# A change to a kernel

A Trainium2 kernel in Tile. Each change is traced through the code before it is run; then its result is given, and at the end why.

## The inputs

From the reference program:

~~~python
D_MODEL = 1024
BATCH = 1
SEQ = 512
DEPTH = 1
HEAD_DIM = 64
RWKV_HEADS = 8
RWKV_WIDTH = RWKV_HEADS * HEAD_DIM
ATT_Q_HEADS = 8
ATT_KV_HEADS = 2
ATT_GROUP = ATT_Q_HEADS // ATT_KV_HEADS
ATT_WIDTH = ATT_Q_HEADS * HEAD_DIM
KV_WIDTH = ATT_KV_HEADS * HEAD_DIM
WINDOW = 128
BLOCK = 128
DECAY_LORA = 32
ICLR_LORA = 32
GATE_LORA = 96
D_FF = 2816
N_BRANCH = 2
RMS_EPS = 1e-6
GN_EPS = 64e-5
RWKV_COLS = 3 * RWKV_WIDTH + DECAY_LORA + ICLR_LORA + GATE_LORA
ATT_COLS = ATT_WIDTH + 2 * KV_WIDTH
GATE_COLS = N_BRANCH * D_MODEL
IN_COLS = RWKV_COLS + ATT_COLS + GATE_COLS
kernel_name = "rwkv7_swa_sink_macaron_hybrid"
_first_inputs = setup_inputs
_narrow_inputs = setup_inputs
~~~

## The kernel

This version passes the check below. Parts that the changes do not touch are left out, as marked.

~~~python
from contextlib import ExitStack, contextmanager
import concourse.bass as bass
import concourse.tile as tile
from concourse import mybir
from concourse._compat import with_exitstack
from concourse.masks import make_identity
F32 = mybir.dt.float32
F32R = mybir.dt.float32r
U8 = mybir.dt.uint8
AF = mybir.ActivationFunctionType
ALU = mybir.AluOpType
AX = mybir.AxisListType
P = 128
T = 512
RW = 512
D = 1024
KT = D // P
DFF = 2816
FT = DFF // P
HALVES = ((0, 12), (12, 10))
HD = 64
C = 64
NCH = T // C
NB = T // P
DECAY = 0.6065306597126334
RMS_EPS = 1e-6
GN_EPS = 64e-5
NEG = -1.0e30
TINY = 1.0e-24
COL_R, COL_K, COL_V, COL_L = 0, 512, 1024, 1536
COL_Q, COL_AK, COL_AV, COL_GR, COL_GA = 1696, 2208, 2336, 2464, 3488
WU = 512
WB = {"a": (4, 4, 4), "b": (3, 3, 3)}
ORDER = ("f0 k0 q0 f1 w0 q1 a0 f2 w1 q2 a1 f3 w2 q3 a2 w3 a3 " + " ".join(f"g{c}" for c in range(16))).split()
class InOrder:
    def __init__(self, tc, engine):
        self.tc, self.engine = tc, engine
    def __getattr__(self, name):
        f = getattr(self.engine, name)
        return lambda *a, **k: self.tc.keep_in_program_order(f(*a, **k))
@with_exitstack
def hybrid_layer_kernel(
    ctx: ExitStack,
    tc: tile.TileContext,
# ... lines 45 to 52 left out
):
    nc = tc.nc
    v, s, g, pe, dma = nc.vector, nc.scalar, nc.gpsimd, nc.tensor, nc.sync
    ALLP = slice(0, P)
    const = ctx.enter_context(tc.tile_pool(name="const", bufs=1))
    big = ctx.enter_context(tc.tile_pool(name="big", bufs=1))
    wpool = ctx.enter_context(tc.tile_pool(name="wpool", bufs=4))
    gp = ctx.enter_context(tc.tile_pool(name="gp", bufs=1))
    dram = ctx.enter_context(tc.tile_pool(name="dram", bufs=1, space=bass.MemoryType.DRAM))
    cur = {}
    ps = ctx.enter_context(tc.tile_pool(name="ps", bufs=4, space=bass.MemoryType.PSUM))
    def debug(name, ap):
        if dbg is not None and name in dbg:
            dma.dma_start(out=dbg[name], in_=ap)
    BUFS = {"g": 8, "t": 4, "hl": 4, "sm": 2, "fs": 2, "pt": 2, "AR": 2, "UV": 2, "GT": 2, "AF": 3, "GI": 1,
            "bv": 2, "qn": 2, "S": 3, "tb": 2, "gt": 1, "xt": 4, "P1": 1, "rq": 2, "rd": 2, "Z": 2, "YT": 2, "h": 24, "mg": 32, "o": 1}
    def slot(tag="g", shape=(P, T), dtype=F32, name=None):
        pool = gp if tag in ("g", "t", "hl", "sm", "fs", "gt") else cur["p"]
        return pool.tile(list(shape), dtype, tag=tag, name=name or tag, bufs=BUFS.get(tag, 1))
    @contextmanager
    def phase(name):
        with tc.tile_pool(name=name, bufs=1) as p_:
            cur["p"] = p_
            yield
    def psmm(st="a"):
        return ps.tile([P, T], F32, tag="mm" + st, name="mm", bufs=1)
    def pssm(st="a"):
        return ps.tile([P, T], F32, tag="sm" + st, name="sm", bufs=3)
    def load_raw(src, nk, nc_, st):
        raw = wpool.tile([P, WU], F32, tag="wr" + st, name="wr", bufs=WB[st][0])
        dma.dma_start(out=raw[:, :nk * nc_].rearrange("p (k c) -> p k c", c=nc_), in_=src)
        return raw
    def split_w(raw, nk, nc_, st):
        n = nk * nc_
        nb = WB[st]
        hi = wpool.tile([P, WU], F32R, tag="wh" + st, name="wh", bufs=nb[1])
        lo = wpool.tile([P, WU], F32R, tag="wl" + st, name="wl", bufs=nb[2])
        s.copy(out=hi[:, :n], in_=raw[:, :n])
        v.tensor_tensor(out=lo[:, :n], in0=raw[:, :n], in1=hi[:, :n].bitcast(F32), op=ALU.subtract)
        return (hi[:, :n].rearrange("p (k c) -> p k c", c=nc_),
                lo[:, :n].rearrange("p (k c) -> p k c", c=nc_))
    def load_cols(w, c0, ncols, k0=0, k1=KT, st="a", raws=None):
        r = []
        view = None if raws else w.rearrange("(k p) c -> p k c", p=P)
        step = WU // ncols
        for k in range(k0, k1, step):
            n = min(step, k1 - k)
            raw = raws.pop(0) if raws else load_raw(view[:, k:k + n, c0:c0 + ncols], n, ncols, st)
            hi, lo = split_w(raw, n, ncols, st)
            r += [(hi[:, i, :], lo[:, i, :]) for i in range(n)]
        return r
    def mm3(acc, lhs, rhs, first=True, last=True):
        n = len(lhs)
        for k in range(n):
            (ah, al), (bh, bl) = lhs[k], rhs[k]
            pe.matmul(acc, lhsT=ah, rhs=bh, start=(first and k == 0), stop=False)
            pe.matmul(acc, lhsT=ah, rhs=bl, start=False, stop=False)
            pe.matmul(acc, lhsT=al, rhs=bh, start=False, stop=(last and k == n - 1))
    def split(src, hi, lo):
        s.copy(out=hi, in_=src)
        v.tensor_tensor(out=lo, in0=src, in1=hi.bitcast(F32), op=ALU.subtract)
    ident = const.tile([P, P], F32, name="ident")
    make_identity(nc, ident)
    ones = const.tile([P, P], F32, name="ones")
    g.memset(ones, 1.0)
    bones = const.tile([P, P], F32, name="bones")
# ... lines 119 to 121 left out
    eps_rms = const.tile([P, 1], F32, name="eps_rms")
# ... lines 123 to 127 left out
    dma.dma_start(out=fn1[0:KT, :], in_=ffn1_norm[0].rearrange("(n p) -> n p", p=P))
    xtok = []
    first = {}
    def load_x(j):
        t_ = slot("xt", (P, NB, 2 * P))
        dma.dma_start(out=t_, in_=xv[:, :, j * 2 * P:(j + 1) * 2 * P])
        xtok.append(t_)
    def load_first(which, w, u, st):
        view = w.rearrange("(k p) c -> p k c", p=P)
        first.setdefault(which, []).append(load_raw(view[:, 4 * u:4 * u + 4, 0:P], 4, P, st))
# ... lines 138 to 147 left out
    fn1c = const.tile([P, KT], F32, name="fn1c")
    v.tensor_copy(out=fn1c, in_=vps[:, 0:KT])
    xT = [slot("g", name="xT") for k in range(KT)]
    x1d = dram.tile([D, T], F32, name="x1d")
    xh = [big.tile([P, T], F32R, name=f"xh{k}") for k in range(KT)]
    xl = [big.tile([P, T], F32R, name=f"xl{k}") for k in range(KT)]
    xhl = list(zip(xh, xl))
    rs = big.tile([P, T], F32, name="rs")
    def gain_split(k, src, gcol):
        a = s.activation(xh[k], src, AF.Copy, scale=gcol)
        return a, v.scalar_tensor_tensor(out=xl[k], in0=src, scalar=gcol, in1=xh[k].bitcast(F32),
                                         op0=ALU.mult, op1=ALU.subtract)
    ssq_acc = {}
    def ssq_add(k, src, e=None):
        sq = slot("t")
        s.activation(sq, src, AF.Square)
        if k == 0:
            ssq_acc["t"] = sq
        else:
            o = slot("t")
            e = e or (v if k in (1, 3, 5, 7) else g)
            e.tensor_tensor(out=o, in0=ssq_acc["t"], in1=sq, op=ALU.add)
            ssq_acc["t"] = o
    def newton(var, y0, o, tag="t", add=None):
        t_ = slot(tag)
        s.activation(t_, y0, AF.Square)
        if add is None:
            v.tensor_tensor(out=t_, in0=var, in1=t_, op=ALU.mult)
        else:
            v.scalar_tensor_tensor(out=t_, in0=var, scalar=add, in1=t_, op0=ALU.add, op1=ALU.mult)
        v.scalar_tensor_tensor(out=o, in0=t_, scalar=-3.0, in1=y0, op0=ALU.add, op1=ALU.mult)
    def rs_finish():
        p_ = pssm()
        pe.matmul(p_, lhsT=ones, rhs=ssq_acc["t"], start=True, stop=True)
        var = slot("t")
        s.activation(var, p_, AF.Identity, scale=1.0 / D, bias=eps_rms)
        y0 = slot("t")
        s.activation(y0, var, AF.Abs_reciprocal_sqrt)
        m_ = slot("t")
        newton(var, y0, m_)
        v.tensor_scalar(out=rs, in0=m_, scalar1=-0.5, scalar2=None, op0=ALU.mult)
# ... lines 189 to 191 left out
    def first_split(j):
        wgu[j] += load_cols(None, 0, P, 0, 4, st="ab"[j], raws=first["gu"[j]])
    def first_mm(k):
        for j in (0, 1):
            mm3(pgu[j], wgu[j][k:k + 1], xhl[k:k + 1], first=(k == 0), last=(k + 1 == KT))
    for k in range(KT):
        p_ = psmm("ab"[k % 2])
# ... lines 199 to 220 left out
    cen = const.tile([P, HD], F32, name="cen")
# ... lines 222 to 224 left out
    gmask = const.tile([P, 3, C], F32, name="gmask")
# ... lines 226 to 231 left out
    mcur = const.tile([P, P], F32, name="mcur")
# ... lines 233 to 235 left out
    pprev = const.tile([P, P], U8, name="pprev")
# ... lines 237 to 241 left out
    negs = const.tile([P, 1], F32, name="negs")
    g.memset(negs, NEG)
    smask = const.tile([P, NCH, C], F32, name="smask")
    g.memset(smask, 1.0)
    g.memset(smask[:, :, 0:1], 0.0)
    ctiny = const.tile([P, 1], F32, name="ctiny")
    g.memset(ctiny, -TINY)
    ctiny2 = const.tile([P, 1], F32, name="ctiny2")
    g.memset(ctiny2, TINY)
    eps_gn = const.tile([P, 1], F32, name="eps_gn")
# ... lines 252 to 256 left out
    def add_rows(name, ap, n):
        nonlocal pos
        g.dma_start(out=vin[pos:pos + n, 0:ap.shape[-1]], in_=ap)
        rows[name] = pos
        pos += n
# ... lines 262 to 274 left out
    NV = pos
    def ffn_h(wg, wu, f0, nf, ahead=None):
        hh = []
        for f in range(f0, f0 + nf):
# ... lines 279 to 297 left out
    for hi_, (f0, nf) in enumerate(HALVES):
        hh = ffn_h(ffn1_w_gate[0], ffn1_w_up[0], f0, nf, [pgu, nextw] if hi_ == 0 else None)
        if hi_ == 0:
# ... lines 301 to 303 left out
            vec = const.tile([P, NV], F32, name="vec")
            v.tensor_copy(out=vec, in_=vps[:, 0:NV])
            def col(name, i=0):
                return vec[:, rows[name] + i:rows[name] + i + 1]
            mu0 = rows["mu"]
            omu = const.tile([P, 14], F32, name="omu")
            v.tensor_scalar(out=omu, in0=vec[:, mu0:mu0 + 14], scalar1=-1.0, scalar2=1.0, op0=ALU.mult, op1=ALU.add)
            hkk = const.tile([P, 4], F32, name="hkk")
            v.tensor_scalar(out=hkk, in0=vec[:, rows["k_k"]:rows["k_k"] + 4], scalar1=0.5, scalar2=None, op0=ALU.mult)
            omka = const.tile([P, 4], F32, name="omka")
            v.tensor_scalar(out=omka, in0=vec[:, rows["k_a"]:rows["k_a"] + 4], scalar1=-1.0, scalar2=1.0,
                            op0=ALU.mult, op1=ALU.add)
            hlnw = const.tile([P, 4], F32, name="hlnw")
            v.tensor_scalar(out=hlnw, in0=vec[:, rows["ln_w"]:rows["ln_w"] + 4], scalar1=-0.5, scalar2=None, op0=ALU.mult)
            qkg = const.tile([P, 2], F32, name="qkg")
            v.tensor_tensor(out=qkg[:, 0:1], in0=col("qn"), in1=col("kn"), op=ALU.mult)
            v.tensor_scalar(out=qkg[:, 1:2], in0=qkg[:, 0:1], scalar1=-0.5 * HD ** -0.5, scalar2=None, op0=ALU.mult)
            sink = const.tile([P, 8], F32, name="sink")
# ... lines 322 to 336 left out
    win = w_in[0]
    def evac_shift(p_, mi, o, n=P):
        pt = slot("pt", (P, T + 4))
        g.memset(pt[:, 0:1], 0.0)
        v.tensor_tensor(out=pt[:n, 1:T + 1], in0=p_[:n], in1=rs[:n], op=ALU.mult)
        s.activation(o[:n], pt[:n, 1:T + 1], AF.Copy, scale=omu[:n, mi:mi + 1])
        v.scalar_tensor_tensor(out=o[:n], in0=pt[:n, 0:T], scalar=vec[:n, mu0 + mi:mu0 + mi + 1],
                               in1=o[:n], op0=ALU.mult, op1=ALU.add)
        return o
    mix1 = phase("mix1")
# ... lines 347 to 359 left out
    lod = dram.tile([3, RW, T], F32, name="lod")
    lw = load_cols(win, COL_L, 192)
    p0 = pssm()
    mm3(p0, [(a[:, 0:P], b[:, 0:P]) for a, b in lw], xhl)
    evac_shift(p0, 12, l0, HD)
    p1 = pssm("b")
    mm3(p1, [(a[:, HD:HD + P], b[:, HD:HD + P]) for a, b in lw], xhl)
    evac_shift(p1, 13, l1, 96)
    s.activation(l0[0:32], l0[0:32], AF.Tanh)
    s.activation(l1[0:96], l1[0:96], AF.Sigmoid)
    for i in range(4):
        cs = slice(i * P, (i + 1) * P)
        for kind, (w_, l_, k0, k1) in enumerate(((wlo, l0, 0, 32), (wlo, l0, 32, 64), (glo, l1, 0, 96))):
            pz = pssm()
            pe.matmul(pz, lhsT=w_[k0:k1, cs], rhs=l_[k0:k1], start=True, stop=True)
            o = slot("g")
            if kind == 2:
                s.copy(out=o, in_=pz)
            else:
                s.activation(o, pz, AF.Sigmoid, bias=col(("w0", "a0")[kind], i))
            dma.dma_start(out=lod[kind, cs, :], in_=o)
    ARs = [slot("AR", (P, NCH, 3, C)) for i in (0, 1)]
    for a_ in ARs:
        for h in (0, 1):
            hs = slice(h * HD, (h + 1) * HD)
            g.tensor_copy(out=a_[hs, :, 2, :],
                          in_=ident[hs, hs].unsqueeze(1).broadcast_to([HD, NCH, C]))
# ... lines 387 to 389 left out
    def lod_load(kind, i):
        o = slot("g")
        dma.dma_start(out=o, in_=lod[kind, i * P:(i + 1) * P, :])
        return o
    yd_ = dram.tile([D, T], F32, name="yd_")
    def prep(i, km, rm, vm):
        sg = lod_load(0, i)
        av = lod_load(1, i)
        AR = ARs[i % 2]
# ... lines 399 to 411 left out
        s.activation(E3, dc, AF.Exp, scale=DECAY)
        q = slot("hl", (P, NCH), name="qn")
        v.tensor_tensor(out=q[:, 0:NCH - 1], in0=eM[:, 1:NCH], in1=c3(E2)[:, 0:NCH - 1, C - 1], op=ALU.mult)
        sq = slot("t")
        s.activation(sq, km, AF.Square, scale=col("k_k", i))
        pss = pssm()
        pe.matmul(pss, lhsT=bones, rhs=sq, start=True, stop=True)
        var = slot("t")
        s.activation(var, pss, AF.Relu, bias=ctiny)
        y0 = slot("t")
        s.activation(y0, var, AF.Abs_reciprocal_sqrt, bias=ctiny2)
        m_ = slot("t")
        newton(var, y0, m_, add=TINY)
        nkk = slot("t")
        v.scalar_tensor_tensor(out=nkk, in0=km, scalar=hkk[:, i:i + 1], in1=m_, op0=ALU.mult, op1=ALU.mult)
        v.tensor_tensor(out=AR[:, :, 0, :], in0=c3(nkk), in1=c3(E1), op=ALU.mult)
        BK = slot("BK", (P, NCH, 3, C))
        v.scalar_tensor_tensor(out=nkk, in0=nkk, scalar=-1.0, in1=av, op0=ALU.mult, op1=ALU.mult)
        v.tensor_tensor(out=BK[:, :, 1, :], in0=c3(nkk), in1=c3(E3), op=ALU.mult)
        s.activation(av, av, AF.Identity, scale=col("k_a", i), bias=omka[:, i:i + 1])
        v.tensor_tensor(out=km, in0=km, in1=av, op=ALU.mult)
        v.tensor_tensor(out=BK[:, :, 0, :], in0=c3(km), in1=c3(E3), op=ALU.mult)
        s.copy(out=BK[:, :, 2, :], in_=BK[:, :, 0, :])
        v.tensor_tensor(out=AR[:, :, 1, :], in0=c3(rm), in1=c3(E2), op=ALU.mult)
        v.scalar_tensor_tensor(out=rm, in0=rm, scalar=col("r_k", i), in1=km, op0=ALU.mult, op1=ALU.mult)
        pb = pssm()
        pe.matmul(pb, lhsT=bones, rhs=rm, start=True, stop=True)
        bv = slot("bv")
        v.tensor_tensor(out=bv, in0=pb, in1=vm, op=ALU.mult)
        GT = slot("GT", (P, NCH, 2, 192))
        gm = gmask.rearrange("p a c -> p (a c)").unsqueeze(1).broadcast_to([P, 2, 192])
        for n in range(0, NCH, 2):
            for h, lo_ in ((0, 1), (1, 0)):
                hs = slice(h * HD, (h + 1) * HD)
                pg = pssm()[:, 0:384].rearrange("p (m c) -> p m c", m=2)
                for m in (0, 1):
                    pe.matmul(pg[:, m, :], lhsT=BK[hs, n + m, lo_:lo_ + 2, :], rhs=AR[hs, n + m, :, :],
                              start=True, stop=True)
                v.tensor_tensor(out=GT[:, n:n + 2, h, :], in0=pg, in1=gm, op=ALU.mult)
        pvv = pssm()
        for n in range(NCH):
            ns = slice(n * C, (n + 1) * C)
            pe.matmul(pvv[HD:P, ns], lhsT=vm[0:HD, ns], rhs=cen[0:HD, :], start=True, stop=True)
            pe.matmul(pvv[0:HD, ns], lhsT=vm[HD:P, ns], rhs=cen[HD:P, :], start=True, stop=True)
        UV = slot("UV", (P, NCH, 2, C))
        s.copy(out=UV[HD:P, :, 0, :], in_=c3(pvv)[HD:P])
        v.tensor_copy(out=UV[0:HD, :, 1, :], in_=c3(pvv)[0:HD])
        return dict(AR=AR, GT=GT, UV=UV, q=q, bv=bv)
    def blocks(t, b, i, j):
        base = t[:, i * b:(i + 1) * b, j * b:(j + 1) * b]
        ap = [list(q_) for q_ in base.ap]
        return bass.AP(tensor=base.tensor, offset=base.offset, ap=[ap[0], [2 * b * 17, 8 // b], ap[1], ap[2]])
    def bmm(o, a_, b_, pr, n, b):
        pv_ = pr[:, 0:n * b ** 3].rearrange("p (m s c u) -> p m s c u", m=n, s=b, c=b)
        sh = [HD, b, b, b]
        for m in range(n):
            v.tensor_tensor(out=pv_[:, m], in0=a_[:, m].unsqueeze(2).broadcast_to(sh),
                            in1=b_[:, m].rearrange("p u c -> p c u").unsqueeze(1).broadcast_to(sh), op=ALU.mult)
        v.tensor_reduce(out=o, in_=pv_, axis=AX.X, op=ALU.add)
    def solve(st):
        GT = st["GT"]
        GI = slot("GI", (P, NCH, C))
        g.memset(GI, 0.0)
        U = slot("U", (HD, 16, 16))
        Y = slot("Y", (HD, 16, 16))
        Yf = Y.rearrange("p s u -> p (s u)")
        Uf = U.rearrange("p s u -> p (s u)")
        g.memset(Y, 0.0)
        g.memset(Yf[:, 0:256:17], 1.0)
        ud = dram.tile([2, HD, NCH, HD], F32, name="ud", bufs=2)
        yd = dram.tile([HD, 16, 16], F32, name="yd", bufs=2)
        for h in (0, 1):
            dma.dma_start(out=ud[h], in_=GT[h * HD:(h + 1) * HD, :, h, 0:HD])
        bl = [(h, d) for h in (0, 1) for d in range(4)]
        for h, d in bl:
            p0 = h * 32 + d * 8
            dma.dma_start(out=U[p0:p0 + 8],
                          in_=ud[h, d * 16:(d + 1) * 16, :, d * 16:(d + 1) * 16].rearrange("s n u -> n s u"))
        v.tensor_copy(out=Yf[:, 1:256:34], in_=Uf[:, 1:256:34])
        for b in (2, 4, 8):
            pr = slot("pr", (HD, 512))
            V = slot("V", (HD, 64))[:, 0:8 * b].rearrange("p (m s c) -> p m s c", s=b, c=b)
            bmm(V, blocks(Y, b, 0, 0), blocks(U, b, 0, 1), pr, 8 // b, b)
            bmm(blocks(Y, b, 0, 1), V, blocks(Y, b, 1, 1), pr, 8 // b, b)
        dma.dma_start(out=yd, in_=Y)
        for h, d in bl:
            p0 = h * 32 + d * 8
            r0 = h * HD + d * 16
            dma.dma_start(out=GI[r0:r0 + 16, :, d * 16:(d + 1) * 16], in_=yd[p0:p0 + 8].rearrange("n s c -> s n c"))
        st["GI"] = GI
    def wkv(i, st):
        AR, GT, UV, GI, q = st["AR"], st["GT"], st["UV"], st["GI"], st["q"]
        HS = (slice(0, HD), slice(HD, P))
        OS = (slice(HD, P), slice(0, HD))
        YT = slot("YT", (P, NCH, C))
        v.transpose(YT, GI)
        half = lambda t, j: t.rearrange("p n (d e c) -> p n d e c", d=2, e=2)[:, :, :, j, :]
        YTh, GIh, P1 = half(YT, 0), half(GI, 1), P1s[0]
        p1 = pssm()[:, 0:256].rearrange("p (n d c) -> p n d c", d=2, c=16)
        for n in range(NCH):
            for h in (0, 1):
                pe.matmul(p1[HS[h], n], lhsT=GT[HS[h], n, h, 0:C], rhs=YTh[HS[h], n], start=True, stop=True)
        P1h = half(P1, 0)
        for d in (0, 1):
            s.copy(out=P1h[:, :, d, :], in_=p1[:, :, d, :])
        p2 = pssm()[:, 0:256].rearrange("p (n d c) -> p n d c", d=2, c=16)
        for n in range(NCH):
            for h in (0, 1):
                pe.matmul(p2[HS[h], n], lhsT=P1[HS[h], n, :], rhs=GIh[HS[h], n], start=True, stop=True)
        v.tensor_tensor(out=GIh, in0=p2, in1=GIh, op=ALU.add)
        Y1T = slot("YT")
        Y1Tv = Y1T[:, 0:256].rearrange("p (n c) -> p n c", c=32)
        v.transpose(Y1Tv[0:32], GI[0:32, :, 0:32])
        v.transpose(Y1Tv[64:96], GI[64:96, :, 0:32])
        p1 = pssm()
        for n in range(NCH):
            for h in (0, 1):
                r0 = h * HD
                pe.matmul(p1[r0:r0 + HD, n * 32:(n + 1) * 32], lhsT=GT[r0:r0 + 32, n, h, 0:64],
                          rhs=Y1Tv[r0:r0 + 32, n, :], start=True, stop=True)
        P1 = slot("YT")
        s.copy(out=P1[:, 0:256], in_=p1[:, 0:256])
        p2 = pssm()
        for n in range(NCH):
            for h in (0, 1):
                r0 = h * HD
                pe.matmul(p2[r0:r0 + 32, n * 32:(n + 1) * 32], lhsT=P1[r0 + 32:r0 + HD, n * 32:(n + 1) * 32],
                          rhs=GI[r0 + 32:r0 + HD, n, 32:64], start=True, stop=True)
        p2v = p2[:, 0:256].rearrange("p (n c) -> p n c", c=32)
        v.tensor_copy(out=GI[0:32, :, 32:64], in_=p2v[0:32])
        s.copy(out=GI[64:96, :, 32:64], in_=p2v[64:96])
        Ah = slot("t")
        Ahv = Ah.rearrange("p (n c) -> p n c", c=C)
        AWs = [slot("AF", (P, 4, 2, C), name="AW") for _ in (0, 1)]
        pw = pssm().rearrange("p (n c) -> p n c", c=C)
        for n in range(NCH):
            for h in (0, 1):
                pe.matmul(pw[HS[h], n, :], lhsT=AR[HS[h], n, 0, :], rhs=ident[HS[h], HS[h]], start=True, stop=True)
        for m in (0, 1):
            s.copy(out=AWs[m][:, :, 0, :], in_=pw[:, 4 * m:4 * m + 4])
        pw = pssm().rearrange("p (n c) -> p n c", c=C)
        for n in range(NCH):
            for h in (0, 1):
                pe.matmul(pw[HS[h], n, :], lhsT=GT[OS[h], n, h, 0:C], rhs=UV[OS[h], n, h, :], start=True, stop=True)
        for m in (0, 1):
            v.tensor_copy(out=AWs[m][:, :, 1, :], in_=pw[:, 4 * m:4 * m + 4])
        RFs = [slot("AF", (P, 4, 2, C), name="RF") for _ in (0, 1)]
        for n4 in (0, 4):
            pa = pssm()
            pav = pa.rearrange("p (n a c) -> p n a c", n=4, a=2)
            for n in range(4):
                for h in (0, 1):
                    pe.matmul(pav[HS[h], n, :, :], lhsT=GI[HS[h], n4 + n, :], rhs=AWs[n4 // 4][HS[h], n, :, :],
                              start=True, stop=True)
            s.copy(out=Ahv[:, n4:n4 + 4, :], in_=pav[:, :, 0, :])
            v.tensor_copy(out=UV[0:HD, n4:n4 + 4, 0, :], in_=pav[0:HD, :, 1, :])
            s.copy(out=UV[HD:P, n4:n4 + 4, 1, :], in_=pav[HD:P, :, 1, :])
            pf_ = pssm()
            pfv = pf_.rearrange("p (n c) -> p n c", n=4)
            for n in range(4):
                for h in (0, 1):
                    pe.matmul(pfv[HS[h], n, :], lhsT=Ahv[HS[h], n4 + n, :], rhs=GT[HS[h], n4 + n, h, C:3 * C],
                              start=True, stop=True)
            v.tensor_tensor(out=RFs[n4 // 4].rearrange("p n a c -> p n (a c)"), in0=pfv,
                            in1=AR[:, n4:n4 + 4, 1:3, :].rearrange("p n a c -> p n (a c)"), op=ALU.add)
        py = pssm()
        Z = None
        for n in range(NCH):
            ns = slice(n * C, (n + 1) * C)
            for h in (0, 1):
                pe.matmul(py[HS[h], ns], lhsT=UV[:, n, h, :], rhs=GT[:, n, h, C:2 * C],
                          start=True, stop=(n == 0))
            if n > 0:
                for h in (0, 1):
                    pe.matmul(py[HS[h], ns], lhsT=Z[HS[h], :], rhs=RFs[n // 4][HS[h], n % 4, 0, :], start=False, stop=True)
            if n < NCH - 1:
                pz = pssm()
                for h in (0, 1):
                    pe.matmul(pz[HS[h], 0:C], lhsT=GT[:, n, h, 2 * C:3 * C], rhs=UV[:, n, h, :],
                              start=True, stop=(n == 0))
                if n > 0:
                    for h in (0, 1):
                        pe.matmul(pz[HS[h], 0:C], lhsT=RFs[n // 4][HS[h], n % 4, 1, :], rhs=Z[HS[h], :], start=False, stop=True)
                Z = slot("Z", (P, C))
                s.activation(Z, pz[:, 0:C], AF.Copy, scale=q[:, n:n + 1])
        gl = lod_load(2, i)
        ysb = slot("o")
        s.copy(out=ysb, in_=py)
        sq = slot("t")
        s.activation(sq, py, AF.Square)
        pv_ = pssm()
        pe.matmul(pv_, lhsT=bones, rhs=sq, start=True, stop=True)
        var = slot("t")
        s.activation(var, pv_, AF.Identity, scale=1.0 / HD, bias=eps_gn)
        y0 = slot("t")
        s.activation(y0, var, AF.Abs_reciprocal_sqrt)
        m_ = slot("t")
        newton(var, y0, m_)
        v.tensor_tensor(out=ysb, in0=ysb, in1=m_, op=ALU.mult)
        v.tensor_scalar(out=ysb, in0=ysb, scalar1=hlnw[:, i:i + 1], scalar2=col("ln_b", i),
                        op0=ALU.mult, op1=ALU.add)
        v.tensor_tensor(out=ysb, in0=ysb, in1=st["bv"], op=ALU.add)
        v.tensor_tensor(out=ysb, in0=ysb, in1=gl, op=ALU.mult)
        debug(f"yr{i}", ysb)
        dma.dma_start(out=yd_[i * P:(i + 1) * P, :], in_=ysb)
    def proj1(c0, st="a"):
        p_ = psmm(st)
        mm3(p_, load_cols(win, c0, P, st=st), xhl)
        return p_
    def qk_norm(p_, gcol, o):
        v.tensor_tensor(out=o, in0=p_, in1=rs, op=ALU.mult)
        sq = slot("tb")
        s.activation(sq, o, AF.Square)
        pss = pssm("b")
        pe.matmul(pss, lhsT=bones, rhs=sq, start=True, stop=True)
        var = slot("tb")
        s.activation(var, pss, AF.Identity, scale=1.0 / HD, bias=eps_rms)
        y0 = slot("tb")
        s.activation(y0, var, AF.Abs_reciprocal_sqrt)
        newton(var, y0, y0, "S")
        v.scalar_tensor_tensor(out=o, in0=o, scalar=gcol, in1=y0, op0=ALU.mult, op1=ALU.mult)
    def att_kv():
        kn = slot("kn")
        qk_norm(proj1(COL_AK), qkg[:, 1:2], kn)
        ks = slot("ks")
        for h in (0, 1):
            dma.dma_start(out=ks[h * HD:(h + 1) * HD, :], in_=kn[(1 - h) * HD:(2 - h) * HD, :])
        vT = slot("tb")
        v.tensor_tensor(out=vT, in0=proj1(COL_AV), in1=rs, op=ALU.mult)
        pvt = pssm("b")
        for b in range(NB):
            pe.transpose(pvt[:, b * P:(b + 1) * P], vT[:, b * P:(b + 1) * P], ident)
        vtok = slot("vtok")
        s.copy(out=vtok, in_=pvt)
        vtv = vtok.rearrange("p (b c) -> p b c", c=P)
        return (kn, ks), vtv
    def att_q(i):
        p_ = proj1(COL_Q + i * P)
        qr = slot("qn")
        s.copy(out=qr, in_=p_)
        sq = slot("tb")
        s.activation(sq, p_, AF.Square)
        pq = pssm("b")[:, 0:2 * NB].rearrange("p (b h) -> p b h", h=2)
        for b in range(NB):
            pe.matmul(pq[:, b, :], lhsT=sq[:, b * P:(b + 1) * P], rhs=bones[:, 0:P:HD], start=True, stop=True)
        rq = slot("rq", (P, 4, NB, 2))
        var, y0, t0, o = (rq[:, j] for j in range(4))
        v.tensor_tensor(out=var, in0=pq, in1=rsc[:, 1, :].unsqueeze(2).broadcast_to([P, NB, 2]), op=ALU.mult)
        v.tensor_scalar(out=var, in0=var, scalar1=RMS_EPS, scalar2=None, op0=ALU.add)
        s.activation(y0, var, AF.Abs_reciprocal_sqrt)
        v.tensor_tensor(out=t0, in0=y0, in1=y0, op=ALU.mult)
        v.tensor_tensor(out=t0, in0=t0, in1=var, op=ALU.mult)
        v.tensor_scalar(out=t0, in0=t0, scalar1=-0.5, scalar2=1.5, op0=ALU.mult, op1=ALU.add)
        v.tensor_tensor(out=o, in0=t0, in1=y0, op=ALU.mult)
        v.tensor_tensor(out=o, in0=o, in1=rsc[:, 0, :].unsqueeze(2).broadcast_to([P, NB, 2]), op=ALU.mult)
        return qr, o
    def att(i, q_, kd, vtv):
        qn, rq = q_
        kv = i // 2
        po = pssm("b").rearrange("p (b h c) -> p b h c", b=NB, h=2)
        rd = slot("rd", (P, NB, 2))
        for h in (0, 1):
            hq = 2 * i + h
            hs = slice(h * HD, (h + 1) * HD)
            S = slot("S")
            Sv = S.rearrange("p (b c) -> p b c", c=P)
            for b2 in (0, 1):
                pS = pssm("b")
                pSv = pS.rearrange("p (b a c) -> p b a c", b=2, a=2)
                for bb in (0, 1):
                    b = 2 * b2 + bb
                    qs = qn[hs, b * P:(b + 1) * P]
                    if b == 0:
                        pe.matmul(pSv[:, 0, 1, :], lhsT=qs, rhs=kd[(kv + h) % 2][hs, 0:P], start=True, stop=True)
                    else:
                        pe.matmul(pSv[:, bb, :, :], lhsT=qs, rhs=kd[(kv + h) % 2][hs, (b - 1) * P:(b + 1) * P],
                                  start=True, stop=True)
                s.copy(out=Sv[:, 2 * b2:2 * b2 + 2, :], in_=pSv[:, :, 1, :])
                for bb in (0, 1):
                    b = 2 * b2 + bb
                    v.copy_predicated(out=Sv[:, b, :], mask=pprev, data=negs.broadcast_to([P, P]) if b == 0 else pSv[:, bb, 0, :])
            sm = slot("sm", (P, 4, 8))
            mx, nm, es, dn = (sm[:, a, 0:4] for a in range(4))
            v.tensor_reduce(out=mx, in_=Sv, axis=AX.X, op=ALU.max)
            v.tensor_tensor(out=mx, in0=mx, in1=rq[:, :, h], op=ALU.mult)
            v.tensor_scalar(out=nm, in0=mx, scalar1=sink[:, hq:hq + 1], scalar2=-1.0, op0=ALU.max, op1=ALU.mult)
            for b in range(NB):
                s.activation(Sv[:, b, :], Sv[:, b, :], AF.Exp, scale=rq[:, b, h:h + 1], bias=nm[:, b:b + 1],
                             accum_out=dn[:, b:b + 1])
            s.activation(es, nm, AF.Exp, bias=sink[:, hq:hq + 1])
            v.tensor_tensor(out=dn, in0=dn, in1=es, op=ALU.add)
            v.reciprocal(out=rd[:, :, h], in_=dn)
            pT = pssm("b")
            for b in range(NB):
                pe.transpose(pT[:, b * P:(b + 1) * P], Sv[:, b, :], ident)
            pTv = pT.rearrange("p (b c) -> p b c", c=P)
            Pc, Pp = slot("S", name="Pc"), slot("S", name="Pp")
            v.tensor_tensor(out=Pc.rearrange("p (b c) -> p b c", c=P), in0=pTv,
                            in1=mcur.unsqueeze(1).broadcast_to([P, NB, P]), op=ALU.mult)
            v.tensor_tensor(out=Pp[:, 0:3 * P], in0=pT[:, P:4 * P], in1=Pc[:, P:4 * P], op=ALU.subtract)
            for b in range(NB):
                bs = slice(b * P, (b + 1) * P)
                pe.matmul(po[:, b, h, :], lhsT=Pc[:, bs], rhs=vtv[:, b, kv * HD:(kv + 1) * HD],
                          start=True, stop=(b == 0))
                if b > 0:
                    pe.matmul(po[:, b, h, :], lhsT=Pp[:, (b - 1) * P:b * P], rhs=vtv[:, b - 1, kv * HD:(kv + 1) * HD],
                              start=False, stop=True)
        ot = slot("S", name="ot")
        v.tensor_tensor(out=ot.rearrange("p (b h c) -> p b h c", b=NB, h=2).rearrange("p b h c -> p (b h) c"),
                        in0=po.rearrange("p b h c -> p (b h) c"),
                        in1=rd.rearrange("p b h -> p (b h)").unsqueeze(2).broadcast_to([P, 2 * NB, HD]), op=ALU.mult)
        pt2 = pssm("b")
        for b in range(NB):
            pe.transpose(pt2[:, b * P:(b + 1) * P], ot[:, b * P:(b + 1) * P], ident)
        o = slot("S", name="ya")
        s.copy(out=o, in_=pt2)
        dma.dma_start(out=yd_[(4 + i) * P:(5 + i) * P, :], in_=o)
        debug(f"ya{i}", o)
    def krv(i):
        return [evac_shift(proj1(c0 + i * P), m0 + i, slot("g")) for c0, m0 in ((COL_K, 4), (COL_R, 0), (COL_V, 8))]
    def front(i):
        st = prep(i, *krv(i))
        solve(st)
        return st
    gd = dram.tile([2 * D, T], F32, name="gd")
    def gates(c):
        t_ = slot("gt")
        v.tensor_tensor(out=t_, in0=proj1(COL_GR + c * P, "ba"[c >= 8 and c % 2]), in1=rs, op=ALU.mult)
        dma.dma_start(out=gd[c * P:(c + 1) * P, :], in_=t_)
    st = [None] * 4
    kvs = None
    qs = [None] * 4
    for step in ORDER:
        what, i = step[0], int(step[1:])
        if what == "f":
            st[i] = front(i)
        elif what == "w":
            wkv(i, st[i])
        elif what == "k":
            kvs = att_kv()
        elif what == "a":
            att(i, qs[i], *kvs)
        elif what == "q":
            qs[i] = att_q(i)
        else:
            gates(i)
    mix1.__exit__(None, None, None)
    with phase("mix2"):
        mg = []
        ys = []
        for i in range(KT):
            o = slot("g")
            dma.dma_start(out=o, in_=yd_[i * P:(i + 1) * P, :])
            h_ = slot("mg", dtype=F32R)
            l_ = slot("mg", dtype=F32R)
            split(o, h_, l_)
            ys.append((h_, l_))
# ... lines 769 to 807 left out
    rcol = const.tile([P, NB], F32, name="rcol")
# ... lines 809 to 814 left out
    fs = const.tile([P, NB, 8], F32, name="fs")
    ov = out[0].rearrange("(b p) d -> p b d", p=P)
    for hi_, (f0, nf) in enumerate(HALVES):
# ... lines 818 to 826 left out
            def down(f, b):
                bs = slice(b * P, (b + 1) * P)
                mm3(pds[b], [(a[:, bs], c[:, bs]) for a, c in hh[f:f + 1]], wd[f:f + 1],
                    first=(f == 0), last=(f + 1 == nf))
# ... lines 831 to 857 left out
_INS = ["x", "ffn1_norm", "ffn1_w_gate", "ffn1_w_up", "ffn1_w_down", "mix_norm", "w_in", "rwkv_mu", "rwkv_w0",
# ... lines 859 to 861 left out
_OUTS = [((1, 512, 1024), "float32")]
def kernel(**inputs):
# ... lines 864 to 870 left out
    for name in _INS:
        a = _np.ascontiguousarray(inputs[name])
        arrays[f"in_{name}_dram"] = a
        args.append(nc.dram_tensor(f"in_{name}_dram", a.shape, _mybir.dt.from_np(a.dtype), kind="ExternalInput").ap())
    for i, (shape, dtype) in enumerate(_OUTS):
        dt = _mybir.dt.from_np(_np.dtype(dtype))
        args.append(nc.dram_tensor(f"out_{i}_dram", shape, dt, kind="ExternalOutput").ap())
# ... lines 878 to 883 left out
~~~

## The check

Each version is built for the chip and then run in the instruction-level simulator with its race detector on. The run must end, and the outputs must be finite and agree with the reference within bounds. A version can fail by a data race, a semaphore race, a deadlock, NaN or inf, wrong values, a read of memory that it has not written, or a refusal by the build. The simulator fills memory that was never written with NaN and refuses most reads of bytes that still belong to an earlier tile. Tile gives a tile its slot at its first write; tiles of one tag take their slots in the order in which the code first writes them, while other ready work may be reordered; a deadlock over slots is found when the kernel is built.

## Change 1, to the kernel above

~~~diff
--- before.py
+++ after.py
@@ -31,13 +31,34 @@
 COL_Q, COL_AK, COL_AV, COL_GR, COL_GA = 1696, 2208, 2336, 2464, 3488
 WU = 512
 WB = {"a": (4, 4, 4), "b": (3, 3, 3)}
-ORDER = ("f0 k0 q0 f1 w0 q1 a0 f2 w1 q2 a1 f3 w2 q3 a2 w3 a3 " + " ".join(f"g{c}" for c in range(16))).split()
+JOBS = ("k0 r0 v0 K V q0 k1 r1 v1 q1 g0 g1 k2 r2 v2 g2 q2 g3 k3 r3 v3 g4 q3 g5 "
+        + " ".join(f"g{c}" for c in range(6, 16))).split()
+STEPS = "p0 c p1 w0 a1 p2 w1 a2 p3 w2 a3 w3".split()
+RATIO = 1.4
 class InOrder:
     def __init__(self, tc, engine):
         self.tc, self.engine = tc, engine
     def __getattr__(self, name):
         f = getattr(self.engine, name)
         return lambda *a, **k: self.tc.keep_in_program_order(f(*a, **k))
+class Interleaved:
+    def __init__(self, pe, ahead):
+        self.pe, self.ahead, self.credit = pe, ahead, 0.0
+    def spend(self, ns):
+        self.credit += RATIO * ns
+        while self.credit > 0:
+            self.credit -= next(self.ahead, 1e9)
+    def matmul(self, out, lhsT, rhs, **k):
+        self.pe.matmul(out, lhsT=lhsT, rhs=rhs, **k)
+        self.spend(4 * max(_free(lhsT), _free(rhs)) / 2.4)
+    def transpose(self, out, in_, ident):
+        self.pe.transpose(out, in_, ident)
+        self.spend(_free(in_) / 2.4)
+def _free(a):
+    n = 1
+    for d in a.shape[1:]:
+        n *= d
+    return n
 @with_exitstack
 def hybrid_layer_kernel(
     ctx: ExitStack,
@@ -367,11 +388,52 @@
     evac_shift(p1, 13, l1, 96)
     s.activation(l0[0:32], l0[0:32], AF.Tanh)
     s.activation(l1[0:96], l1[0:96], AF.Sigmoid)
+    gd = dram.tile([2 * D, T], F32, name="gd")
+    COLS = {"k": COL_K, "r": COL_R, "v": COL_V, "q": COL_Q, "K": COL_AK, "V": COL_AV, "g": COL_GR}
+    SHIFT = {"k": 4, "r": 0, "v": 8}
+    done = {}
+    def finish(what, p_):
+        c, i = what[0], int(what[1:] or 0)
+        if c in SHIFT:
+            o = evac_shift(p_, SHIFT[c] + i, slot("g"))
+        elif c == "q":
+            o = slot("qn")
+            s.copy(out=o, in_=p_)
+        else:
+            o = slot("gt" if c == "g" else "tb")
+            v.tensor_tensor(out=o, in0=p_, in1=rs, op=ALU.mult)
+            if c == "g":
+                dma.dma_start(out=gd[i * P:(i + 1) * P, :], in_=o)
+        done[what] = o
+    def dense_stream():
+        units = [(j, u) for j in range(len(JOBS)) for u in (0, 1)]
+        ws = []
+        for n, (j, u) in enumerate(units):
+            sx = "ab"[j % 2]
+            while len(ws) <= min(n + 2, len(units) - 1):
+                j2, u2 = units[len(ws)]
+                c0 = COLS[JOBS[j2][0]] + int(JOBS[j2][1:] or 0) * P
+                ws.append(load_cols(win, c0, P, 4 * u2, 4 * u2 + 4, st="ab"[j2 % 2]))
+            if u == 0:
+                p_ = psmm(sx)
+            for k in range(4):
+                mm3(p_, ws[n][k:k + 1], xhl[4 * u + k:4 * u + k + 1], first=(u + k == 0), last=(u == 1 and k == 3))
+                yield 640.0
+            if u == 1:
+                finish(JOBS[j], p_)
+                yield 0.0
+    dense = dense_stream()
+    sp = Interleaved(pe, dense)
+    def need(what):
+        while what not in done:
+            next(dense)
+        return done.pop(what)
+    st = [None] * 4
     for i in range(4):
         cs = slice(i * P, (i + 1) * P)
         for kind, (w_, l_, k0, k1) in enumerate(((wlo, l0, 0, 32), (wlo, l0, 32, 64), (glo, l1, 0, 96))):
             pz = pssm()
-            pe.matmul(pz, lhsT=w_[k0:k1, cs], rhs=l_[k0:k1], start=True, stop=True)
+            sp.matmul(pz, lhsT=w_[k0:k1, cs], rhs=l_[k0:k1], start=True, stop=True)
             o = slot("g")
             if kind == 2:
                 s.copy(out=o, in_=pz)
@@ -415,7 +477,7 @@
         sq = slot("t")
         s.activation(sq, km, AF.Square, scale=col("k_k", i))
         pss = pssm()
-        pe.matmul(pss, lhsT=bones, rhs=sq, start=True, stop=True)
+        sp.matmul(pss, lhsT=bones, rhs=sq, start=True, stop=True)
         var = slot("t")
         s.activation(var, pss, AF.Relu, bias=ctiny)
         y0 = slot("t")
@@ -435,7 +497,7 @@
         v.tensor_tensor(out=AR[:, :, 1, :], in0=c3(rm), in1=c3(E2), op=ALU.mult)
         v.scalar_tensor_tensor(out=rm, in0=rm, scalar=col("r_k", i), in1=km, op0=ALU.mult, op1=ALU.mult)
         pb = pssm()
-        pe.matmul(pb, lhsT=bones, rhs=rm, start=True, stop=True)
+        sp.matmul(pb, lhsT=bones, rhs=rm, start=True, stop=True)
         bv = slot("bv")
         v.tensor_tensor(out=bv, in0=pb, in1=vm, op=ALU.mult)
         GT = slot("GT", (P, NCH, 2, 192))
@@ -445,14 +507,14 @@
                 hs = slice(h * HD, (h + 1) * HD)
                 pg = pssm()[:, 0:384].rearrange("p (m c) -> p m c", m=2)
                 for m in (0, 1):
-                    pe.matmul(pg[:, m, :], lhsT=BK[hs, n + m, lo_:lo_ + 2, :], rhs=AR[hs, n + m, :, :],
+                    sp.matmul(pg[:, m, :], lhsT=BK[hs, n + m, lo_:lo_ + 2, :], rhs=AR[hs, n + m, :, :],
                               start=True, stop=True)
                 v.tensor_tensor(out=GT[:, n:n + 2, h, :], in0=pg, in1=gm, op=ALU.mult)
         pvv = pssm()
         for n in range(NCH):
             ns = slice(n * C, (n + 1) * C)
-            pe.matmul(pvv[HD:P, ns], lhsT=vm[0:HD, ns], rhs=cen[0:HD, :], start=True, stop=True)
-            pe.matmul(pvv[0:HD, ns], lhsT=vm[HD:P, ns], rhs=cen[HD:P, :], start=True, stop=True)
+            sp.matmul(pvv[HD:P, ns], lhsT=vm[0:HD, ns], rhs=cen[0:HD, :], start=True, stop=True)
+            sp.matmul(pvv[0:HD, ns], lhsT=vm[HD:P, ns], rhs=cen[HD:P, :], start=True, stop=True)
         UV = slot("UV", (P, NCH, 2, C))
         s.copy(out=UV[HD:P, :, 0, :], in_=c3(pvv)[HD:P])
         v.tensor_copy(out=UV[0:HD, :, 1, :], in_=c3(pvv)[0:HD])
@@ -510,14 +572,14 @@
         p1 = pssm()[:, 0:256].rearrange("p (n d c) -> p n d c", d=2, c=16)
         for n in range(NCH):
             for h in (0, 1):
-                pe.matmul(p1[HS[h], n], lhsT=GT[HS[h], n, h, 0:C], rhs=YTh[HS[h], n], start=True, stop=True)
+                sp.matmul(p1[HS[h], n], lhsT=GT[HS[h], n, h, 0:C], rhs=YTh[HS[h], n], start=True, stop=True)
         P1h = half(P1, 0)
         for d in (0, 1):
             s.copy(out=P1h[:, :, d, :], in_=p1[:, :, d, :])
         p2 = pssm()[:, 0:256].rearrange("p (n d c) -> p n d c", d=2, c=16)
         for n in range(NCH):
             for h in (0, 1):
-                pe.matmul(p2[HS[h], n], lhsT=P1[HS[h], n, :], rhs=GIh[HS[h], n], start=True, stop=True)
+                sp.matmul(p2[HS[h], n], lhsT=P1[HS[h], n, :], rhs=GIh[HS[h], n], start=True, stop=True)
         v.tensor_tensor(out=GIh, in0=p2, in1=GIh, op=ALU.add)
         Y1T = slot("YT")
         Y1Tv = Y1T[:, 0:256].rearrange("p (n c) -> p n c", c=32)
@@ -527,7 +589,7 @@
         for n in range(NCH):
             for h in (0, 1):
                 r0 = h * HD
-                pe.matmul(p1[r0:r0 + HD, n * 32:(n + 1) * 32], lhsT=GT[r0:r0 + 32, n, h, 0:64],
+                sp.matmul(p1[r0:r0 + HD, n * 32:(n + 1) * 32], lhsT=GT[r0:r0 + 32, n, h, 0:64],
                           rhs=Y1Tv[r0:r0 + 32, n, :], start=True, stop=True)
         P1 = slot("YT")
         s.copy(out=P1[:, 0:256], in_=p1[:, 0:256])
@@ -535,7 +597,7 @@
         for n in range(NCH):
             for h in (0, 1):
                 r0 = h * HD
-                pe.matmul(p2[r0:r0 + 32, n * 32:(n + 1) * 32], lhsT=P1[r0 + 32:r0 + HD, n * 32:(n + 1) * 32],
+                sp.matmul(p2[r0:r0 + 32, n * 32:(n + 1) * 32], lhsT=P1[r0 + 32:r0 + HD, n * 32:(n + 1) * 32],
                           rhs=GI[r0 + 32:r0 + HD, n, 32:64], start=True, stop=True)
         p2v = p2[:, 0:256].rearrange("p (n c) -> p n c", c=32)
         v.tensor_copy(out=GI[0:32, :, 32:64], in_=p2v[0:32])
@@ -546,13 +608,13 @@
         pw = pssm().rearrange("p (n c) -> p n c", c=C)
         for n in range(NCH):
             for h in (0, 1):
-                pe.matmul(pw[HS[h], n, :], lhsT=AR[HS[h], n, 0, :], rhs=ident[HS[h], HS[h]], start=True, stop=True)
+                sp.matmul(pw[HS[h], n, :], lhsT=AR[HS[h], n, 0, :], rhs=ident[HS[h], HS[h]], start=True, stop=True)
         for m in (0, 1):
             s.copy(out=AWs[m][:, :, 0, :], in_=pw[:, 4 * m:4 * m + 4])
         pw = pssm().rearrange("p (n c) -> p n c", c=C)
         for n in range(NCH):
             for h in (0, 1):
-                pe.matmul(pw[HS[h], n, :], lhsT=GT[OS[h], n, h, 0:C], rhs=UV[OS[h], n, h, :], start=True, stop=True)
+                sp.matmul(pw[HS[h], n, :], lhsT=GT[OS[h], n, h, 0:C], rhs=UV[OS[h], n, h, :], start=True, stop=True)
         for m in (0, 1):
             v.tensor_copy(out=AWs[m][:, :, 1, :], in_=pw[:, 4 * m:4 * m + 4])
         RFs = [slot("AF", (P, 4, 2, C), name="RF") for _ in (0, 1)]
@@ -561,7 +623,7 @@
             pav = pa.rearrange("p (n a c) -> p n a c", n=4, a=2)
             for n in range(4):
                 for h in (0, 1):
-                    pe.matmul(pav[HS[h], n, :, :], lhsT=GI[HS[h], n4 + n, :], rhs=AWs[n4 // 4][HS[h], n, :, :],
+                    sp.matmul(pav[HS[h], n, :, :], lhsT=GI[HS[h], n4 + n, :], rhs=AWs[n4 // 4][HS[h], n, :, :],
                               start=True, stop=True)
             s.copy(out=Ahv[:, n4:n4 + 4, :], in_=pav[:, :, 0, :])
             v.tensor_copy(out=UV[0:HD, n4:n4 + 4, 0, :], in_=pav[0:HD, :, 1, :])
@@ -570,7 +632,7 @@
             pfv = pf_.rearrange("p (n c) -> p n c", n=4)
             for n in range(4):
                 for h in (0, 1):
-                    pe.matmul(pfv[HS[h], n, :], lhsT=Ahv[HS[h], n4 + n, :], rhs=GT[HS[h], n4 + n, h, C:3 * C],
+                    sp.matmul(pfv[HS[h], n, :], lhsT=Ahv[HS[h], n4 + n, :], rhs=GT[HS[h], n4 + n, h, C:3 * C],
                               start=True, stop=True)
             v.tensor_tensor(out=RFs[n4 // 4].rearrange("p n a c -> p n (a c)"), in0=pfv,
                             in1=AR[:, n4:n4 + 4, 1:3, :].rearrange("p n a c -> p n (a c)"), op=ALU.add)
@@ -579,19 +641,19 @@
         for n in range(NCH):
             ns = slice(n * C, (n + 1) * C)
             for h in (0, 1):
-                pe.matmul(py[HS[h], ns], lhsT=UV[:, n, h, :], rhs=GT[:, n, h, C:2 * C],
+                sp.matmul(py[HS[h], ns], lhsT=UV[:, n, h, :], rhs=GT[:, n, h, C:2 * C],
                           start=True, stop=(n == 0))
             if n > 0:
                 for h in (0, 1):
-                    pe.matmul(py[HS[h], ns], lhsT=Z[HS[h], :], rhs=RFs[n // 4][HS[h], n % 4, 0, :], start=False, stop=True)
+                    sp.matmul(py[HS[h], ns], lhsT=Z[HS[h], :], rhs=RFs[n // 4][HS[h], n % 4, 0, :], start=False, stop=True)
             if n < NCH - 1:
                 pz = pssm()
                 for h in (0, 1):
-                    pe.matmul(pz[HS[h], 0:C], lhsT=GT[:, n, h, 2 * C:3 * C], rhs=UV[:, n, h, :],
+                    sp.matmul(pz[HS[h], 0:C], lhsT=GT[:, n, h, 2 * C:3 * C], rhs=UV[:, n, h, :],
                               start=True, stop=(n == 0))
                 if n > 0:
                     for h in (0, 1):
-                        pe.matmul(pz[HS[h], 0:C], lhsT=RFs[n // 4][HS[h], n % 4, 1, :], rhs=Z[HS[h], :], start=False, stop=True)
+                        sp.matmul(pz[HS[h], 0:C], lhsT=RFs[n // 4][HS[h], n % 4, 1, :], rhs=Z[HS[h], :], start=False, stop=True)
                 Z = slot("Z", (P, C))
                 s.activation(Z, pz[:, 0:C], AF.Copy, scale=q[:, n:n + 1])
         gl = lod_load(2, i)
@@ -600,7 +662,7 @@
         sq = slot("t")
         s.activation(sq, py, AF.Square)
         pv_ = pssm()
-        pe.matmul(pv_, lhsT=bones, rhs=sq, start=True, stop=True)
+        sp.matmul(pv_, lhsT=bones, rhs=sq, start=True, stop=True)
         var = slot("t")
         s.activation(var, pv_, AF.Identity, scale=1.0 / HD, bias=eps_gn)
         y0 = slot("t")
@@ -614,46 +676,36 @@
         v.tensor_tensor(out=ysb, in0=ysb, in1=gl, op=ALU.mult)
         debug(f"yr{i}", ysb)
         dma.dma_start(out=yd_[i * P:(i + 1) * P, :], in_=ysb)
-    def proj1(c0, st="a"):
-        p_ = psmm(st)
-        mm3(p_, load_cols(win, c0, P, st=st), xhl)
-        return p_
-    def qk_norm(p_, gcol, o):
-        v.tensor_tensor(out=o, in0=p_, in1=rs, op=ALU.mult)
+    def qk_norm(x_, gcol, o):
         sq = slot("tb")
-        s.activation(sq, o, AF.Square)
+        s.activation(sq, x_, AF.Square)
         pss = pssm("b")
-        pe.matmul(pss, lhsT=bones, rhs=sq, start=True, stop=True)
+        sp.matmul(pss, lhsT=bones, rhs=sq, start=True, stop=True)
         var = slot("tb")
         s.activation(var, pss, AF.Identity, scale=1.0 / HD, bias=eps_rms)
         y0 = slot("tb")
         s.activation(y0, var, AF.Abs_reciprocal_sqrt)
         newton(var, y0, y0, "S")
-        v.scalar_tensor_tensor(out=o, in0=o, scalar=gcol, in1=y0, op0=ALU.mult, op1=ALU.mult)
-    def att_kv():
+        v.scalar_tensor_tensor(out=o, in0=x_, scalar=gcol, in1=y0, op0=ALU.mult, op1=ALU.mult)
+    def att_kv(kraw, vT):
         kn = slot("kn")
-        qk_norm(proj1(COL_AK), qkg[:, 1:2], kn)
+        qk_norm(kraw, qkg[:, 1:2], kn)
         ks = slot("ks")
         for h in (0, 1):
             dma.dma_start(out=ks[h * HD:(h + 1) * HD, :], in_=kn[(1 - h) * HD:(2 - h) * HD, :])
-        vT = slot("tb")
-        v.tensor_tensor(out=vT, in0=proj1(COL_AV), in1=rs, op=ALU.mult)
         pvt = pssm("b")
         for b in range(NB):
-            pe.transpose(pvt[:, b * P:(b + 1) * P], vT[:, b * P:(b + 1) * P], ident)
+            sp.transpose(pvt[:, b * P:(b + 1) * P], vT[:, b * P:(b + 1) * P], ident)
         vtok = slot("vtok")
         s.copy(out=vtok, in_=pvt)
         vtv = vtok.rearrange("p (b c) -> p b c", c=P)
         return (kn, ks), vtv
-    def att_q(i):
-        p_ = proj1(COL_Q + i * P)
-        qr = slot("qn")
-        s.copy(out=qr, in_=p_)
+    def att_q(qr):
         sq = slot("tb")
-        s.activation(sq, p_, AF.Square)
+        s.activation(sq, qr, AF.Square)
         pq = pssm("b")[:, 0:2 * NB].rearrange("p (b h) -> p b h", h=2)
         for b in range(NB):
-            pe.matmul(pq[:, b, :], lhsT=sq[:, b * P:(b + 1) * P], rhs=bones[:, 0:P:HD], start=True, stop=True)
+            sp.matmul(pq[:, b, :], lhsT=sq[:, b * P:(b + 1) * P], rhs=bones[:, 0:P:HD], start=True, stop=True)
         rq = slot("rq", (P, 4, NB, 2))
         var, y0, t0, o = (rq[:, j] for j in range(4))
         v.tensor_tensor(out=var, in0=pq, in1=rsc[:, 1, :].unsqueeze(2).broadcast_to([P, NB, 2]), op=ALU.mult)
@@ -682,9 +734,9 @@
                     b = 2 * b2 + bb
                     qs = qn[hs, b * P:(b + 1) * P]
                     if b == 0:
-                        pe.matmul(pSv[:, 0, 1, :], lhsT=qs, rhs=kd[(kv + h) % 2][hs, 0:P], start=True, stop=True)
+                        sp.matmul(pSv[:, 0, 1, :], lhsT=qs, rhs=kd[(kv + h) % 2][hs, 0:P], start=True, stop=True)
                     else:
-                        pe.matmul(pSv[:, bb, :, :], lhsT=qs, rhs=kd[(kv + h) % 2][hs, (b - 1) * P:(b + 1) * P],
+                        sp.matmul(pSv[:, bb, :, :], lhsT=qs, rhs=kd[(kv + h) % 2][hs, (b - 1) * P:(b + 1) * P],
                                   start=True, stop=True)
                 s.copy(out=Sv[:, 2 * b2:2 * b2 + 2, :], in_=pSv[:, :, 1, :])
                 for bb in (0, 1):
@@ -703,7 +755,7 @@
             v.reciprocal(out=rd[:, :, h], in_=dn)
             pT = pssm("b")
             for b in range(NB):
-                pe.transpose(pT[:, b * P:(b + 1) * P], Sv[:, b, :], ident)
+                sp.transpose(pT[:, b * P:(b + 1) * P], Sv[:, b, :], ident)
             pTv = pT.rearrange("p (b c) -> p b c", c=P)
             Pc, Pp = slot("S", name="Pc"), slot("S", name="Pp")
             v.tensor_tensor(out=Pc.rearrange("p (b c) -> p b c", c=P), in0=pTv,
@@ -711,10 +763,10 @@
             v.tensor_tensor(out=Pp[:, 0:3 * P], in0=pT[:, P:4 * P], in1=Pc[:, P:4 * P], op=ALU.subtract)
             for b in range(NB):
                 bs = slice(b * P, (b + 1) * P)
-                pe.matmul(po[:, b, h, :], lhsT=Pc[:, bs], rhs=vtv[:, b, kv * HD:(kv + 1) * HD],
+                sp.matmul(po[:, b, h, :], lhsT=Pc[:, bs], rhs=vtv[:, b, kv * HD:(kv + 1) * HD],
                           start=True, stop=(b == 0))
                 if b > 0:
-                    pe.matmul(po[:, b, h, :], lhsT=Pp[:, (b - 1) * P:b * P], rhs=vtv[:, b - 1, kv * HD:(kv + 1) * HD],
+                    sp.matmul(po[:, b, h, :], lhsT=Pp[:, (b - 1) * P:b * P], rhs=vtv[:, b - 1, kv * HD:(kv + 1) * HD],
                               start=False, stop=True)
         ot = slot("S", name="ot")
         v.tensor_tensor(out=ot.rearrange("p (b h c) -> p b h c", b=NB, h=2).rearrange("p b h c -> p (b h) c"),
@@ -722,39 +774,24 @@
                         in1=rd.rearrange("p b h -> p (b h)").unsqueeze(2).broadcast_to([P, 2 * NB, HD]), op=ALU.mult)
         pt2 = pssm("b")
         for b in range(NB):
-            pe.transpose(pt2[:, b * P:(b + 1) * P], ot[:, b * P:(b + 1) * P], ident)
+            sp.transpose(pt2[:, b * P:(b + 1) * P], ot[:, b * P:(b + 1) * P], ident)
         o = slot("S", name="ya")
         s.copy(out=o, in_=pt2)
         dma.dma_start(out=yd_[(4 + i) * P:(5 + i) * P, :], in_=o)
         debug(f"ya{i}", o)
-    def krv(i):
-        return [evac_shift(proj1(c0 + i * P), m0 + i, slot("g")) for c0, m0 in ((COL_K, 4), (COL_R, 0), (COL_V, 8))]
-    def front(i):
-        st = prep(i, *krv(i))
-        solve(st)
-        return st
-    gd = dram.tile([2 * D, T], F32, name="gd")
-    def gates(c):
-        t_ = slot("gt")
-        v.tensor_tensor(out=t_, in0=proj1(COL_GR + c * P, "ba"[c >= 8 and c % 2]), in1=rs, op=ALU.mult)
-        dma.dma_start(out=gd[c * P:(c + 1) * P, :], in_=t_)
-    st = [None] * 4
-    kvs = None
-    qs = [None] * 4
-    for step in ORDER:
-        what, i = step[0], int(step[1:])
-        if what == "f":
-            st[i] = front(i)
-        elif what == "w":
+    for what in STEPS:
+        i = int(what[1:] or 0)
+        if what[0] == "p":
+            st[i] = prep(i, *(need(c + str(i)) for c in "krv"))
+            solve(st[i])
+        elif what[0] == "w":
             wkv(i, st[i])
-        elif what == "k":
-            kvs = att_kv()
-        elif what == "a":
-            att(i, qs[i], *kvs)
-        elif what == "q":
-            qs[i] = att_q(i)
         else:
-            gates(i)
+            if what == "c":
+                kvs = att_kv(need("K"), need("V"))
+            att(i, att_q(need(f"q{i}")), *kvs)
+    for _ in dense:
+        pass
     mix1.__exit__(None, None, None)
     with phase("mix2"):
         mg = []
~~~

### Trace

1. The hunks, in order.
- Constants: `ORDER` becomes `JOBS`, `STEPS` and `RATIO`. `Interleaved` and `_free` are added. `BUFS` is not in the diff, so `"tb": 2`, `"qn": 2`, `"gt": 1`, `"g": 8` stay.
- Before the lora loop: `gd` moves up. `finish`, `dense_stream`, `sp` and `need` are new. They touch tags g, qn, gt, tb, PSUM mma/mmb and weight tags wr/wh/wl.
- The lora, `prep`, `wkv` and `att` matmuls go from `pe` to `sp`, with the same operands.
- `proj1` is removed. `qk_norm`, `att_kv` and `att_q` take SBUF tiles that `finish` wrote.
- `STEPS` loop: the order is p0 c p1 w0 a1 and so on, then the stream is drained.

2. Python paths. `"K"[1:]` is empty, so `int(what[1:] or 0)` is 0, and step "c" also gives i = 0, so it runs `att(0, att_q(need("q0")), ...)`. `finish` issues no `sp` call, and `mm3` uses `pe`, so the generator is never re-entered. After exhaustion `next(self.ahead, 1e9)` drives the credit far negative and the while loop ends. Every `need` names a job in `JOBS` once: k, r, v, q for 0..3 plus K and V. This closes.

3. Can the weight slots of the stream run out? At unit n, `while len(ws) <= min(n + 2, len(units) - 1)` loads up to unit n+2. At n=0 units 0, 1 (job 0, "a") and 2 (job 1, "b") are loaded. At n=1 unit 3 ("b") joins. At n=2 unit 4 (job 2, "a") joins, when units 0 and 1 have had their matmuls emitted. Each unit is one [128, 512] raw, hi and lo, since `step = 512 // 128 = 4`. At most two or three units per letter are live against bufs 4 and 3. The last trip is capped by `len(units) - 1`. Closed.

4. PSUM accumulation. `psmm(sx)` has one buffer per letter, and jobs alternate. Job j+2 writes mma only after `finish(JOBS[j], p_)` has been emitted. `first=(u + k == 0)` is true only at u=0, k=0, and `last` only at u=1, k=3. Chain matmuls of other tiles fall between them. The Trainium skill's PSUM page says a first matmul clears written bits over its own 2 KiB bank, and each such tile occupies a whole bank ([128, 512] F32 = 2 KiB per partition), so no foreign group loses its bits. The eight banks are mma, mmb, 3 of sma and 3 of smb, as before. Closed.

5. How far does the stream run ahead? A lora matmul spends 4·512/2.4 = 853 ns, times 1.4 = 1195. The 12 of them pay about 14336/640 = 22 steps of the 8 per job, so k0 and r0 are finished and v0 is near its end. In `prep(0)` there are two 512-wide matmuls (2389), 16 of width 192 (448 each, 7168) and 16 of width 64 (149 each, 2389), in all about 11950, or 19 steps. K and V are therefore finished around the end of p0. The exact point does not matter for what follows, because step c calls `need` for both.

6. Who holds the `tb` slots when `att_kv` starts? `att_kv(need("K"), need("V"))` evaluates both arguments first. For both, `finish` runs `o = slot("gt" if c == "g" else "tb")` and `v.tensor_tensor(out=o, in0=p_, in1=rs, op=ALU.mult)`. The K tile is the first `tb` write and takes slot 0. The V tile is the second and takes slot 1. `BUFS["tb"]` is 2, so the tag is full. `JOBS` places V directly after K, with no `tb` user between them.

7. Can the next `tb` tile get a slot? `qk_norm` begins `sq = slot("tb")`, `s.activation(sq, x_, AF.Square)`. It needs K or V to be released.
- K (`x_`) has two readers: this Square, which itself needs the slot, and the final `v.scalar_tensor_tensor(out=o, in0=x_, scalar=gcol, in1=y0, ...)`. That one needs y0, which comes from var, from pss, and from `sp.matmul(pss, lhsT=bones, rhs=sq, ...)`. So K's release waits for `sq`.
- V (`vT`) is read only by `sp.transpose(pvt[...], vT[...], ident)`.

8. Might the transposes be reordered ahead and free V? Their operands vT and ident are ready. Their output is `pvt = pssm("b")`, tag smb, and an earlier tile of that tag is `pss = pssm("b")` inside `qk_norm`. Tiles of one tag are first written in code order, so pvt's first write comes after pss's, and pss's first write reads `sq`. V's release thus waits for `sq` as well. Both exits are shut, and the cycle is sq → slot of K or V → sq.

9. Did the version before avoid it? There K was scaled into `kn = slot("kn")`, a tag of its own, and `vT = slot("tb")` came after sq, var and y0. Those two slots rotated: var took the second, y0 reused sq's after the bones matmul, and vT reused var's after `newton`. The new code needs K, V, sq, var and y0 over two slots, with K and V live throughout.

10. Remaining places, briefly. `qn`: at step c q0 is held; q1 may finish while q0 is live, which fills 2. `g`: `prep(i)` holds km, rm, vm, sg and av, and the stream may finish the next k, r, v inside it. The tags of E1, E2, E3 and dc are in left-out lines of `prep`, so the sum cannot be formed. `gt`: one buffer, each tile read by one DMA right away, closed. `att_q` now squares the SBUF copy of the same values, harmless numerically. `gd`, moved up, is still written before any printed later use.

11. Weighing. The `tb` cycle rests on printed lines and holds on every schedule: five tiles pass through two slots while two of them stay live. It is found when the kernel is built, before any value is computed. The possible pressure on `g` is less certain and would have the same form. The forecast is a deadlock over slots.

Verdict before the run: it deadlocks (chance of passing: 3 in 100).

### Result

The version deadlocked.

~~~text
DeadlockException: Deadlock detected!
Tile tb_3609 (needed by I-3610, InstActivation from kernel.py::681) is waiting for a slot of tag 'tb' (without tag= or offset=, a tile's tag is its name) of pool 'mix1' (bufs=2); all of that tag's slots are held by tb_3459, tb_3525.
Tile Y_6013 (needed by I-6014, InstMemset from kernel.py::541) is waiting for a slot of tag 'Y' (without tag= or offset=, a tile's tag is its name) of pool 'mix1' (bufs=1); all of that tag's slots are held by Y_5053.
Tile pt_4978 (needed by I-4979, InstMemset from kernel.py::361) is waiting for a slot of tag 'pt' (without tag= or offset=, a tile's tag is its name) of pool 'mix1' (bufs=2); all of that tag's slots are held by pt_4783, pt_4910.
Tile GI_5050 (needed by I-5051, InstMemset from kernel.py::536) is waiting for a slot of tag 'GI' (without tag= or offset=, a tile's tag is its name) of pool 'mix1' (bufs=1); all of that tag's slots are held by GI_4085.
Tile qn_4597 (needed by I-4598, InstTensorCopy from kernel.py::401) is waiting for a slot of tag 'qn' (without tag= or offset=, a tile's tag is its name) of pool 'mix1' (bufs=2); all of that tag's slots are held by qn_3653, qn_3989.
Tile wh_4985 (needed by I-4987, InstTensorCopy from kernel.py::111) is waiting for a slot of tag 'wha' of pool 'wpool' (bufs=4); all of that tag's slots are held by wh_4601, wh_4645, wh_4790, wh_4839.
Tile wr_5358 (needed by I-5359, InstDMACopy from kernel.py::104) is waiting for a slot of tag 'wra' of pool 'wpool' (bufs=4); all of that tag's slots are held by wr_4983, wr_5011, wr_5193, wr_5236.
Tile mm_4706 (needed by I-4707, InstMatmult from kernel.py::129) is waiting for a slot of tag 'mma' of pool 'ps' (bufs=1); all of that tag's slots are held by mm_4520.
Tile mm_5510 (needed by I-5511, InstMatmult from kernel.py::129) is waiting for a slot of tag 'mmb' of pool 'ps' (bufs=1); all of that tag's slots are held by mm_5364.
[cut]
~~~

## Trying a fix

Steps 6 to 8 found it: `tb_3609` is the Square's tile in `qk_norm`; `tb_3459` and `tb_3525` are K and V. Both get homes outside `tb`: `kn` and `vtok` cost no space. Likely akin, step 10's `g`: `k3` finishes before `prep(2)`. The message is cut.

~~~diff
--- before.py
+++ after.py
@@ -32,6 +32,6 @@
 WU = 512
 WB = {"a": (4, 4, 4), "b": (3, 3, 3)}
-JOBS = ("k0 r0 v0 K V q0 k1 r1 v1 q1 g0 g1 k2 r2 v2 g2 q2 g3 k3 r3 v3 g4 q3 g5 "
-        + " ".join(f"g{c}" for c in range(6, 16))).split()
+JOBS = ("k0 r0 v0 K V q0 k1 r1 v1 q1 g0 g1 k2 r2 v2 g2 q2 g3 g4 g5 g6 k3 r3 v3 q3 "
+        + " ".join(f"g{c}" for c in range(7, 16))).split()
 STEPS = "p0 c p1 w0 a1 p2 w1 a2 p3 w2 a3 w3".split()
 RATIO = 1.4
@@ -401,5 +401,5 @@
             s.copy(out=o, in_=p_)
         else:
-            o = slot("gt" if c == "g" else "tb")
+            o = slot({"g": "gt", "K": "kn", "V": "vtok"}[c])
             v.tensor_tensor(out=o, in0=p_, in1=rs, op=ALU.mult)
             if c == "g":
@@ -689,5 +689,5 @@
         v.scalar_tensor_tensor(out=o, in0=x_, scalar=gcol, in1=y0, op0=ALU.mult, op1=ALU.mult)
     def att_kv(kraw, vT):
-        kn = slot("kn")
+        kn = kraw
         qk_norm(kraw, qkg[:, 1:2], kn)
         ks = slot("ks")
~~~

K is normalised in place in `kn`, as before the change. V leaves `vtok` after its transposes, which precede the copy that needs the slot. Then `tb` carries sq, var and y0 in rotation. No pool grows. Moving g4 to g6 ahead puts `k3` behind the `g` tiles of `prep(2)`, and every job still appears once. The remaining risk is `g` pressure from left-out lines, or another tag that the cut message hides; a pass is likelier than not. Chance of passing: 75 in 100.

The patched version passed the check.

The run confirms that the patch cures the `tb` deadlock; the patched version was not run on a chip. It keeps the interleaving. The copy into `vtok` gains no wait that matters, since it already follows V's transposes. The `JOBS` hunk gives up the earlier place of k3, r3, v3 and q3. It rests on a guess at left-out lines of `prep`: it was not tested alone, and pressure on `g` stays unproven.

## Why change 1 failed

The rule comes from the check's statement of Tile: a tile takes its slot at first write, and tiles of one tag are first written in code order. A slot is free again only after its holder's last use, so two parked tiles whose last uses depend on a third tile of a two-slot tag close a cycle. Before the change K lived in `kn` and V was first written after the normalisation's tiles, so the two slots rotated.

On a chip. The build stops while the instructions are being ordered, so no program exists and nothing reaches a chip.

The trace in hindsight. Steps 6 to 8 decided it: they named both holders, the activation that waits, and why the transposes could not free V first. Step 5's counts hold: 14336/640 is 22.4 and 11946/640 is 18.7.

Step 10 left pressure on `g` open and saw that q0 and q1 can fill `qn`. The message does list a wait on `qn`, but the patched version keeps that tag's two slots and passes. There q2 still comes up after step c has emitted q0's last reads, so its wait ends once `att(0)` can run. The pass does not settle whether `g` would have blocked with the old order of `JOBS`. Step 1's list of tags leaves out `pt`, which `finish` takes through `evac_shift`; the message lists a wait on it too, and the patched version keeps its two slots.

To carry over. When tiles are computed ahead and parked in a scratch tag, count the parked tiles together with the consumer's own first writes in that tag, and check whether any parked tile can be released before the consumer gets its slot.
